# A change to a kernel

A Trainium2 kernel in Tile. Each change is traced through the code before it is run; then its result is given, and at the end why.

## The inputs

From the reference program:

~~~python
D_MODEL = 1024
BATCH = 1
SEQ = 256
DEPTH = 2
RET_HEADS = 4
RET_QK_DIM = D_MODEL // RET_HEADS
RET_V_DIM = 2 * RET_QK_DIM
RET_QK_TOTAL = RET_HEADS * RET_QK_DIM
RET_V_TOTAL = RET_HEADS * RET_V_DIM
RET_IN_COLS = 2 * RET_QK_TOTAL + 2 * RET_V_TOTAL
RET_CHUNK = 128
ROPE_BASE = 10000.0
CONV_WIDTH = 3
D_FF = 7 * D_MODEL // 2
N_EXPERTS = 8
TOP_K = 2
NORM_EPS = 1e-6
kernel_name = "hybrid_retention_shortconv_moe"
_drawn_inputs = setup_inputs
def setup_inputs(seed: int = 0) -> dict:
    key = jax.random.key(seed)
    ks = jax.random.split(key, 24)
    def w(k, shape, fan_in):
        return jax.random.normal(k, shape, jnp.float32) * (fan_in ** -0.5)
    def gain(k):
        return 1.0 + 0.02 * jax.random.normal(k, (D_MODEL,), jnp.float32)
    return {
        "x": jax.random.normal(ks[0], (BATCH, SEQ, D_MODEL), jnp.float32),
        "norm_mix0": gain(ks[1]),
        "ret_w_in": w(ks[2], (D_MODEL, RET_IN_COLS), D_MODEL),
        "ret_w_out": w(ks[3], (RET_V_TOTAL, D_MODEL), RET_V_TOTAL),
        "norm_ffn0": gain(ks[4]),
        "ffn_w_gate": w(ks[5], (D_MODEL, D_FF), D_MODEL),
        "ffn_w_up": w(ks[6], (D_MODEL, D_FF), D_MODEL),
        "ffn_w_down": w(ks[7], (D_FF, D_MODEL), D_FF),
        "norm_mix1": gain(ks[8]),
        "conv_w_in": w(ks[9], (D_MODEL, 3 * D_MODEL), D_MODEL),
        "conv_w": w(ks[10], (CONV_WIDTH, D_MODEL), CONV_WIDTH),
        "conv_w_out": w(ks[11], (D_MODEL, D_MODEL), D_MODEL),
        "norm_ffn1": gain(ks[12]),
        "moe_router": w(ks[13], (D_MODEL, N_EXPERTS), D_MODEL),
        "moe_w_gate": w(ks[14], (N_EXPERTS, D_MODEL, D_FF), D_MODEL),
        "moe_w_up": w(ks[15], (N_EXPERTS, D_MODEL, D_FF), D_MODEL),
        "moe_w_down": w(ks[16], (N_EXPERTS, D_FF, D_MODEL), D_FF),
        "norm_final": gain(ks[17]),
    }
def setup_inputs(seed=0):
    import zlib
    import numpy as np
    out = dict(_drawn_inputs(seed))
    spreads = {}
    factors = {}
    for name, (base, spread) in spreads.items():
        noise = np.random.default_rng([zlib.crc32(name.encode()), seed]).standard_normal(out[name].shape)
        drawn = base * np.exp(spread * noise) if base else spread * noise
        out[name] = __import__('jax').numpy.asarray(drawn.astype(out[name].dtype))
    for name, factor in factors.items():
        out[name] = (out[name] * factor).astype(out[name].dtype)
    return out
~~~

## The kernel

This version passes the check below. Parts that the changes do not touch are left out, as marked.

~~~python
from contextlib import ExitStack
import numpy as np
import concourse.bass as bass
import concourse.tile as tile
from concourse import mybir
F32 = mybir.dt.float32
F32R = mybir.dt.float32r
I32 = mybir.dt.int32
BF16 = mybir.dt.bfloat16
AF = mybir.ActivationFunctionType
OP = mybir.AluOpType
AX = mybir.AxisListType
P = 128
S = 256
D = 1024
NE = 8
NU = 14
EPS = 1e-6
N_DENSE = 90
N_MOE = 3 * NU * NE
NPC = N_DENSE + N_MOE
C_ID, C_COS, C_SIN, C_MASK = 0, 128, 384, 640
C_IOTA, C_LT, C_ONES, C_TRI, C_E = 2176, 2304, 2432, 2560, 2624
C_ALL = 2640
R_BUFS = 14
H_BUFS = 4
L_BUFS = 4
LA = 2
WARM = 6
WARM0 = 8
WARM2 = 3
COUNT_AT = 10
MU = 7
CAP = 96
NG = CAP // 32
def consumption_order():
    order = list(range(N_DENSE))
    for s in range(MU * NE):
        order += [N_DENSE + 6 * s + i for i in range(4)]
        if s:
            order += [N_DENSE + 6 * s - 2, N_DENSE + 6 * s - 1]
    return order + [NPC - 2, NPC - 1]
class Trunk:
    def __init__(self, ctx, tc, w, x, gT, gfin, convw, router, cst, eoh, out):
        self.ctx, self.tc, self.nc = ctx, tc, tc.nc
        self.w, self.x, self.convw, self.gfin = w, x, convw, gfin
        self.router, self.cst, self.eoh, self.out, self.gT_dram = router, cst, eoh, out, gT
        self.order = consumption_order()
        pool = lambda name, bufs, **k: ctx.enter_context(tc.tile_pool(name=name, bufs=bufs, **k))
        self.rawp = pool("raw", R_BUFS)
        self.com = pool("common", 1)
        self.sm = pool("small", 4)
        self.dense = ExitStack()
        pool = lambda name, bufs, **k: self.dense.enter_context(tc.tile_pool(name=name, bufs=bufs, **k))
        self.hp = pool("wh", H_BUFS, side="right")
        self.lp = pool("wl", L_BUFS, side="right")
        self.accp = pool("acc", 4, space=bass.MemoryType.PSUM)
        self.psp = pool("ps", 4, space=bass.MemoryType.PSUM)
        self.raw, self.W = {}, {}
# ... lines 60 to 62 left out
    def moe_pools(self):
        self.dense.close()
        pool = lambda name, **k: self.ctx.enter_context(self.tc.tile_pool(name=name, reuse_waits="tile", **k))
        self.xp = pool("x", bufs=1, side="right")
        self.gup = pool("gu", bufs=4, space=bass.MemoryType.PSUM)
        self.accp = pool("macc", bufs=2, space=bass.MemoryType.PSUM)
        self.psp = pool("mps", bufs=2, space=bass.MemoryType.PSUM)
    def ps(self):
        return self.psp.tile([P, 512], F32, name="ps")
    def bank(self):
        return self.accp.tile([P, 512], F32, name="acc")
    def banks(self):
        return [[self.bank(), self.bank()] for _ in range(2)]
    def dma_next(self, t=None):
        j = self.n_dma
        if j >= NPC:
            return
        if t is None:
            t = self.rawp.tile([P, 2048], F32, name="raw")
        else:
            self.extra.add(j)
        cuts = [slice(0, 2048)]
        if j < 2:
            cuts = [slice(0, 1024), slice(1024, 2048)]
        elif j == NPC - 1:
            cuts = [slice(0, 1024), slice(1024, 2048)]
        for f in cuts:
            self.nc.sync.dma_start(t[:, f], self.w[self.order[j]][:, f])
        self.raw[j] = t
        self.n_dma += 1
    def split_next(self, later=None):
        n = self.n_split
        j, half = divmod(n, 2)
        self.W[n] = h, l = self.hp.tile([P, 1024], F32R, name="wh"), self.lp.tile([P, 1024], F32R, name="wl")
        self.n_split += 1
        r = self.raw[j][:, half * 1024:(half + 1) * 1024]
        self.nc.scalar.activation(h, r, AF.Copy)
        def rest(eng):
            eng.tensor_tensor(l, r, h.bitcast(F32), op=OP.subtract)
            if half:
                self.dma_next()
# ... lines 104 to 107 left out
    def ahead(self, n):
        while self.n_split <= min(n, self.limit):
            self.split_next()
    def get(self, piece, half, nk):
        n = 2 * piece + half
        self.ahead(n + self.la)
        return [t.rearrange("p (k c) -> p k c", k=nk) for t in self.W[n]]
    def mm(self, out, lhsT, rhs, start, stop):
        self.nc.tensor.matmul(out, lhsT, rhs, start=start, stop=stop)
    def split(self, h, l, src, scale=None):
        nc = self.nc
        if scale is None:
            nc.scalar.activation(h, src, AF.Copy)
            nc.vector.tensor_tensor(l, src, h.bitcast(F32), op=OP.subtract)
        else:
            nc.scalar.activation(h, src, AF.Copy, scale=scale)
            nc.vector.scalar_tensor_tensor(l, src, scale, h.bitcast(F32), op0=OP.mult, op1=OP.subtract)
    def splits(self, parts):
        nc = self.nc
        for h, l, src, scale in parts:
            nc.scalar.activation(h, src, AF.Copy, scale=scale)
        for h, l, src, scale in parts:
            nc.vector.scalar_tensor_tensor(l, src, scale, h.bitcast(F32), op0=OP.mult, op1=OP.subtract)
    def setup(self):
        nc = self.nc
        self.h = self.com.tile([P, 2, D], F32, name="h")
        self.ident = self.com.tile([P, 128], F32, name="ident")
        self.gT = self.com.tile([P, 4, 8], F32, name="gT")
        self.mhalf = self.com.tile([P, 1], F32, name="mhalf")
        nc.vector.memset(self.mhalf, -0.5)
        self.junk = self.com.tile([P, 512], BF16, name="junk")
        self.zero = self.com.tile([P, 512], BF16, name="zero")
# ... lines 140 to 143 left out
        for tb in range(2):
# ... lines 145 to 152 left out
    def warm(self, n):
        p = self.ps()
        for _ in range(n):
            self.nc.tensor.matmul(p, self.zero[:, 0:P], self.zero, start=True, stop=True)
    def late_setup(self):
        nc = self.nc
        self.cm = self.com.tile([P, C_ALL - C_IOTA], F32, name="cm")
        self.gR = self.com.tile([P, 8, 8], F32, name="gR")
        nc.scalar.dma_start(self.cm, self.cst[:, C_IOTA:C_ALL])
        nc.scalar.dma_start(self.gR, self.router)
    def new_xT(self):
        return [self.com.tile([P, 8, 256], F32R, name="xT", bufs=3) for _ in range(2)]
    def powr(self, out, src):
        self.nc.gpsimd.tensor_tensor(out, src, self.mhalf, op=OP.pow)
    def stats(self, tb):
        nc = self.nc
        ss = self.sm.tile([P, 4], F32, name="ss")
        for hf in range(2):
            nc.scalar.activation(self.junk, self.h[:, tb, hf * 512:(hf + 1) * 512], AF.Square,
                                 accum_out=ss[:, hf:hf + 1])
        return self.rstd(ss)
    def rstd(self, ss):
        nc = self.nc
        nc.vector.tensor_tensor(ss[:, 2:3], ss[:, 0:1], ss[:, 1:2], op=OP.add)
        nc.vector.tensor_scalar(ss[:, 2:3], ss[:, 2:3], 1.0 / D, EPS, op0=OP.mult, op1=OP.add)
        r = self.sm.tile([P, 1], F32, name="rs")
        self.powr(r, ss[:, 2:3])
        return r
    def to_T(self, n, xT, gi):
        nc = self.nc
        tb, q = divmod(n, 2)
        p = self.ps().rearrange("p (k t) -> p k t", k=4)
        for k in range(4):
            kb = 4 * q + k
            nc.tensor.transpose(p[:, k], self.h[:, tb, kb * P:(kb + 1) * P], self.ident)
        t = slice(tb * P, (tb + 1) * P)
        return lambda: self.splits([(xT[0][:, 4 * q + k, t], xT[1][:, 4 * q + k, t], p[:, k],
                                     self.gT[:, gi, 4 * q + k:4 * q + k + 1]) for k in range(4)])
    def add(self, n, accs):
        tb, hf = divmod(n, 2)
        hs = self.h[:, tb, hf * 512:(hf + 1) * 512]
        self.nc.vector.tensor_tensor(hs, hs, accs[tb][hf], op=OP.add)
    def stationary_w(self, piece, xT, early=False):
        o = self.ps().rearrange("p (j t) -> p j t", j=2)
        for j in range(2):
            W = self.get(piece, j, 8)
# ... lines 199 to 207 left out
    def gate_up(self, piece, x, ntb, mid=None, steps=None, first=2):
        o = [self.ps() for _ in range(ntb)]
        def part(half, tb):
            WH, WL = self.get(piece + half // 2, half % 2, 2)
            for k in range(2):
                kb = 2 * half + k
                self.mm(o[tb], x(0, kb, tb), WH[:, k], kb == 0, False)
                self.mm(o[tb], x(1, kb, tb), WH[:, k], False, False)
            for k in range(2):
                kb = 2 * half + k
                self.mm(o[tb], x(0, kb, tb), WL[:, k], False, kb == 7)
# ... lines 219 to 232 left out
    ALL = ((0, 0), (0, 1), (1, 0), (1, 1))
    def rows(self, piece, y, accs, units, first, last, mid=None):
        for k in range(2):
            if k and mid is not None:
                mid()
            WH, WL = self.get(piece, k, 2)
            for tb, hf in units:
                self.mm(accs[tb][hf], y(0, k, tb), WH[:, hf], first and k == 0, False)
                self.mm(accs[tb][hf], y(1, k, tb), WH[:, hf], False, False)
            for tb, hf in units:
                self.mm(accs[tb][hf], y(0, k, tb), WL[:, hf], False, last and k == 1)
    def finish(self, piece, y, accs, trans, order=(0, 2, 1, 3), hold=1):
# ... lines 245 to 256 left out
    def swiglu(self, pool, o, rs):
        nc = self.nc
        hs = []
        for p, r in zip(o, rs):
            sg = pool.tile([P, 256], F32, name="sg", bufs=len(o))
            nc.scalar.activation(sg, p[:, 0:256], AF.Silu, scale=r)
            h = pool.tile([P, 256], F32, name="hid", bufs=len(o))
            nc.vector.scalar_tensor_tensor(h, p[:, 256:512], r, sg, op0=OP.mult, op1=OP.mult)
            hs.append(h)
        return hs
    def hid_T(self, pool, hs, out=None):
        nc = self.nc
        ntb = len(hs)
        p = self.ps()[:, 0:ntb * 256].rearrange("p (k t) -> p k t", k=2)
        for tb in range(ntb):
            for k in range(2):
                nc.tensor.transpose(p[:, k, tb * P:(tb + 1) * P], hs[tb][:, k * P:(k + 1) * P], self.ident)
        hH, hL = out or [pool.tile([P, 2, ntb * P], F32R, name=n, bufs=ntb) for n in ("hH", "hL")]
        self.split(hH, hL, p)
        return lambda a, k, tb: (hH, hL)[a][:, k, tb * P:(tb + 1) * P]
    def retention(self, base, rp, after):
        nc = self.nc
        xT = self.new_xT()
        cs = rp.tile([P, 2, 256], F32, name="cs")
        ev = [self.to_T(n, xT, 0) for n in range(2)]
        ev[0]()
        accs = self.banks()
# ... lines 284 to 286 left out
        def rotary(o, name):
            a = rp.tile([P, 2, 256], F32, name="tmp", bufs=2)
            b = rp.tile([P, 2, 256], F32, name="tmp", bufs=2)
            nc.vector.tensor_tensor(a, o, cos, op=OP.mult)
            nc.vector.tensor_tensor(b, o, sin, op=OP.mult)
            r = rp.tile([P, 2, 256], F32, name=name)
            nc.vector.tensor_tensor(r[:, 0], a[:, 0], b[:, 1], op=OP.subtract)
            nc.vector.tensor_tensor(r[:, 1], b[:, 0], a[:, 1], op=OP.add)
            return r
        def transpose_o(og):
            oT = self.com.tile([P, 2, 4, 256], F32R, name="xT", bufs=3)
            for tb in range(2):
                p = self.ps().rearrange("p (k t) -> p k t", k=4)
                for k in range(4):
                    nc.tensor.transpose(p[:, k], og[tb][:, k * P:(k + 1) * P], self.ident)
                f = (slice(None), slice(None), slice(tb * P, (tb + 1) * P))
                self.split(oT[:, 0][f], oT[:, 1][f], p)
            return [lambda a, k, tb, q=q: oT[:, a, 2 * q + k, tb * P:(tb + 1) * P] for q in range(2)]
        x = lambda a, kb, tb: xT[a][:, kb, tb * P:(tb + 1) * P]
        at = base
        prev = oT = None
        for hd in range(4):
            mask = rp.tile([P, 384], F32, name="mask")
            nc.scalar.dma_start(mask, self.cst[:, C_MASK + hd * 384:C_MASK + (hd + 1) * 384])
            if hd == 0:
                def step0():
                    self.to_T(2, xT, 0)()
                def step1():
                    ev[1]()
                def step3():
                    self.to_T(3, xT, 0)()
                    nc.scalar.dma_start(cs, self.cst[:, C_COS:C_COS + 512].rearrange("p (a t) -> p a t", a=2))
# ... lines 319 to 321 left out
                for r in rs:
                    r2 = self.sm.tile([P, 1], F32, name="r2")
# ... lines 324 to 333 left out
            vH = rp.tile([P, 2, 512], F32R, name="vH")
            vL = rp.tile([P, 2, 512], F32R, name="vL")
# ... lines 336 to 342 left out
            sH = rp.tile([P, 384], F32R, name="sH")
            sL = rp.tile([P, 384], F32R, name="sL")
            def scores():
                sp = self.ps()
                for d in range(2):
                    self.mm(sp[:, 0:256], kT[:, d, 0:P], qT[:, d], d == 0, d == 1)
                for d in range(2):
                    self.mm(sp[:, 256:384], kT[:, d, P:256], qT[:, d, P:256], d == 0, d == 1)
                sm = rp.tile([P, 384], F32, name="tmp", bufs=2)
                for tb, f in ((0, slice(0, 256)), (1, slice(256, 384))):
                    nc.vector.scalar_tensor_tensor(sm[:, f], sp[:, f], rs[tb], mask[:, f],
                                                   op0=OP.mult, op1=OP.mult)
                self.split(sH, sL, sm)
# ... lines 356 to 358 left out
            for tb in range(2):
                sg = rp.tile([P, 512], F32, name="tmp", bufs=2)
# ... lines 361 to 363 left out
            for tb in range(2):
# ... lines 365 to 371 left out
                ss = self.sm.tile([P, 4], F32, name="ss")
# ... lines 373 to 376 left out
                og = rp.tile([P, 512], F32, name="og", bufs=2)
# ... lines 378 to 388 left out
    def ffn(self, base, fp, xT, after, ev):
        x = lambda a, kb, tb: xT[a][:, kb, tb * P:(tb + 1) * P]
        ev()
        accs = self.banks()
        at = base
        hs = rs = None
        for u in range(NU):
            box = {}
            def mid():
                if hs is not None:
                    box["T"] = self.hid_T(fp, hs)
            if u == 0:
                rs = []
                def step1():
                    self.to_T(3, xT, 1)()
                    rs.append(self.stats(0))
# ... lines 405 to 410 left out
            if u:
                def last():
                    box["last"] = self.hid_T(fp, hs)
                self.rows(at, box["T"], accs, self.ALL, u == 1, False, last if u == NU - 1 else None)
                at += 1
        return self.finish(at, box["last"], accs, after, hold=2)
    def conv(self, base, vp, xT, after, ev):
        nc = self.nc
        wc = vp.tile([P, 8, 3], F32, name="wc")
        nc.scalar.dma_start(wc, self.convw)
        late = [self.to_T(n, xT, 2) for n in (1, 3)]
        for f in [ev] + late:
            f()
        accs = self.banks()
        u = vp.tile([P, 2, 258], F32, name="u")
        nc.vector.memset(u[:, :, 0:2], 0.0)
        c = u[:, :, 2:258]
        rows = vp.tile([P, 2, 256], F32, name="rows")
        r1 = rows[:, 0:1].to_broadcast([P, 2, 256])
        r2 = rows[:, 1:2].to_broadcast([P, 2, 256])
        at = base
        y = None
        parts = lambda yT, ys: self.split(yT[0], yT[1], ys)
        of = lambda yT: lambda a, k, tb: yT[a][:, k, tb * P:(tb + 1) * P]
        for cp in range(4):
# ... lines 436 to 451 left out
            ys = vp.tile([P, 2, 256], F32, name="ysb")
# ... lines 453 to 462 left out
            if cp == 3:
                last = self.com.tile([P, 2, 2, 256], F32R, name="xT", bufs=3)
# ... lines 465 to 469 left out
            y = [vp.tile([P, 2, 256], F32R, name=n) for n in ("yH", "yL")] if cp < 3 else last
        y = of(y)
        return self.finish(at, y, accs, after, (0, 1, 2, 3))
    def plain_T(self, n):
        nc = self.nc
        if n == 0:
            self.tT = self.com.tile([P, 8, 256], F32, name="xT", bufs=3)
        tb, q = divmod(n, 2)
# ... lines 478 to 482 left out
        def ev():
            nc.scalar.activation(self.tT[:, 4 * q:4 * q + 4, tb * P:(tb + 1) * P], p, AF.Copy)
            nc.scalar.activation(tH, h, AF.Copy)
            nc.gpsimd.tensor_tensor(tL, h, tH.bitcast(F32), op=OP.subtract)
            if n == 1:
                self.rs0 = self.stats(0)
        return ev
    def moe(self, base, ev, mp):
        nc, tc = self.nc, self.tc
        cm, gR, tT = self.cm, self.gR, self.tT
        iota, LT, ones = (cm[:, c - C_IOTA:c - C_IOTA + 128] for c in (C_IOTA, C_LT, C_ONES))
# ... lines 494 to 496 left out
        small = lambda name, shape: mp.tile([P] + shape, F32, name=name)
        lg, sel, off, pos, gts = (small(n, [2, 8]) for n in ("lg", "sel", "off", "pos", "gts"))
        rs = []
        pl = [self.bank() for _ in range(2)]
        def logits(tb, q):
            for kb in range(4 * q, 4 * q + 4):
                self.mm(pl[tb][:, 0:8], tT[:, kb, tb * P:(tb + 1) * P], gR[:, kb], kb == 0, kb == 7)
        def select(tb):
# ... lines 505 to 507 left out
            c1 = mp.tile([P, 8, 8], F32, name="c1")
            c2 = mp.tile([P, 8, 8], F32, name="c2")
            rank = mp.tile([P, 8], F32, name="rank")
# ... lines 511 to 517 left out
        def positions():
            self.mm(pp[:, 8:16], LT, sel[:, 1], False, True)
            nc.vector.tensor_scalar(off, sel, -1000.0, 1000.0, op0=OP.mult, op1=OP.add)
            nc.vector.tensor_tensor(pos, off, pp[:, 0:16].rearrange("p (a b) -> p a b", a=2), op=OP.add)
        def one_hot(pr, t):
            nc.vector.tensor_tensor(t, iota[:, None, None, :].to_broadcast([P, 2, 2, P]),
                                    pos[:, :, 2 * pr:2 * pr + 2, None].to_broadcast([P, 2, 2, P]), op=OP.is_equal)
        new_oneh = lambda: mp.tile([P, 2, 2, P], F32R, name="oneh")
        PS = {0: new_oneh()}
        mx = small("mx", [2])
        ex = small("ex", [2, 8])
        def gates1():
            for tb in range(2):
                nc.vector.tensor_scalar(lg[:, tb], lg[:, tb], rs[tb], None, op0=OP.mult)
            nc.vector.tensor_reduce(mx, lg, axis=AX.X, op=OP.max)
            nc.vector.tensor_tensor(ex, lg, mx[:, :, None].to_broadcast([P, 2, 8]), op=OP.subtract)
            nc.gpsimd.tensor_tensor(ex, ebase, ex, op=OP.pow)
        def gates2():
            nc.vector.tensor_tensor(ex, ex, sel, op=OP.mult)
            nc.vector.tensor_reduce(mx, ex, axis=AX.X, op=OP.add)
            nc.vector.reciprocal(mx, mx)
            nc.vector.tensor_tensor(gts, ex, mx[:, :, None].to_broadcast([P, 2, 8]), op=OP.mult)
        fl = small("fl", [2, 8])
        fr = small("fr", [1])
        def overflow1():
            nc.vector.tensor_scalar(fl, pos, CAP - 0.5, None, op0=OP.is_gt)
            nc.vector.tensor_tensor(fl, fl, sel, op=OP.mult)
            nc.vector.tensor_reduce(fr, fl, axis=AX.XY, op=OP.add)
        def overflow2():
            p = self.ps()
            self.mm(p[:, 0:1], ones, fr, True, True)
            self.ovf = mp.tile([P, 1], I32, name="ovf")
            return lambda: nc.vector.tensor_copy(self.ovf, p[:, 0:1])
        PT, XP, GS, RR = {}, {}, {}, {}
        def gather(pr, kb, which=(0, 1)):
            a, b = which[0], which[-1] + 1
            p = self.ps()
            o = p[:, 0:(b - a) * CAP].rearrange("p (e t) -> p e t", t=CAP)
            for tb in range(2):
                for src in (tH, tL):
                    self.mm(o, src[:, tb, kb * P:(kb + 1) * P], PS[pr][:, tb, a:b, 0:CAP],
                            tb == 0 and src is tH, tb == 1 and src is tL)
            if pr not in XP:
                XP[pr] = self.xp.tile([P, 8, 2, CAP], F32, name="X", bufs=2)
            nc.vector.scalar_tensor_tensor(XP[pr][:, kb, a:b], o, self.gT[:, 3, kb:kb + 1], RR[pr][:, a:b],
                                           op0=OP.mult, op1=OP.mult)
        def row_factors(pr):
            p = self.ps()
            o = p[:, 0:2 * CAP].rearrange("p (e t) -> p e t", t=CAP)
            for tb in range(2):
                self.mm(o, rs[tb].to_broadcast([P, P]), PS[pr].bitcast(F32)[:, tb, :, 0:CAP], tb == 0, tb == 1)
            RR[pr] = mp.tile([P, 2, CAP], F32, name="rrow", bufs=2)
            nc.vector.tensor_copy(RR[pr], o)
        def slots(pr):
            t = PS[pr].bitcast(F32)
            p = self.ps()
            for i in range(2):
                for tb in range(2):
                    nc.tensor.transpose(p[:, (2 * i + tb) * P:(2 * i + tb + 1) * P], t[:, tb, i], self.ident)
            PT[pr] = mp.tile([P, 2, 2, P], F32R, name="onehT")
            nc.scalar.activation(PT[pr].rearrange("p e b t -> p (e b t)"), p, AF.Copy)
        def slot_gates(pr):
            t = PS[pr].bitcast(F32)
            p = self.ps()
            for i in range(2):
                e = 2 * pr + i
                for tb in range(2):
                    self.mm(p[:, i:i + 1], t[:, tb, i], gts[:, tb, e:e + 1], tb == 0, tb == 1)
            GS[pr] = mp.tile([P, 2], F32, name="gs", bufs=2)
            nc.vector.tensor_copy(GS[pr], p[:, 0:2])
        Y = {}
        def scale_y(e, accs):
            g = GS[e // 2][0:CAP, e % 2:e % 2 + 1]
            yH, yL = (self.xp.tile([P, D], F32R, name=n) for n in ("yH", "yL"))
            raw = self.xp.tile([P, 768], F32, name="yraw")
            q = self.xp.tile([P, 256], F32, name="yq")
            nc.vector.tensor_copy(raw[CAP:P, 0:512], accs[0][CAP:P, :])
            nc.vector.tensor_copy(raw[CAP:P, 512:768], accs[1][CAP:P, 0:256])
            for i in range(NG):
                nc.scalar.dma_start(q[32 * i:32 * i + 32], raw[CAP:P, 256 * i:256 * i + 256])
            for a, n, at in ((accs[0], 512, 0), (accs[1], 256, 512)):
                f = slice(at, at + n)
                self.split(yH[0:CAP, f], yL[0:CAP, f], a[0:CAP, 0:n], g)
            Y[e] = yH, yL
            def rest():
                self.split(yH[0:CAP, 768:D], yL[0:CAP, 768:D], q[0:CAP], g)
            return rest
        def scatter(e, hf, tb):
            f = slice(hf * 512, (hf + 1) * 512)
            p = self.ps()
            for a in range(2):
                self.mm(p, PT[e // 2][0:CAP, e % 2, tb], Y[e][a][0:CAP, f], a == 0, a == 1)
            nc.vector.tensor_tensor(self.h[:, tb, f], self.h[:, tb, f], p, op=OP.add)
        rs.append(self.rs0)
        logits(0, 0)
        logits(0, 1)
        last = self.plain_T(3)
# ... lines 615 to 619 left out
        for _ in range(2):
            self.dma_next(self.com.tile([P, 2048], F32, name="xT", bufs=3))
# ... lines 622 to 631 left out
        for kb in range(8):
            gather(0, kb, (0,))
        late = {}
        def extras(s):
            e, u = divmod(s, MU)
            pr = e // 2
            if s == 0:
                return {1: gates1}
            if s == 1:
                return {1: gates2}
            if s == 2:
                return {1: overflow1, 2: lambda: overflow2()()}
            if e and u in (1, 2):
                hf = u - 1
                f = {1: lambda: scatter(e - 1, hf, 0), 2: lambda: scatter(e - 1, hf, 1)}
                if u == 1:
                    f[3] = late.pop(e - 1)
                elif e % 2 and pr < 3:
                    def nxt():
                        PS[pr + 1] = new_oneh()
                        one_hot(pr + 1, PS[pr + 1])
                        row_factors(pr + 1)
                    f[3] = nxt
                return f
            if u > 2 and (e == 0 or e % 2 and pr < 3):
                a = (0, (1,)) if e == 0 else (pr + 1, (0, 1))
                f = {q: (lambda kb: lambda: gather(a[0], kb, a[1]))(2 * u - 7 + q) for q in (1, 2)}
                if e == 0 and u == 3:
                    f[3] = lambda: slots(0)
                if e == 0 and u == 4:
                    f[3] = lambda: slot_gates(0)
                return f
            if e and e % 2 == 0 and u == 5:
                return {1: lambda: slots(pr), 2: lambda: slot_gates(pr)}
            return {}
        at = base
        hid = accs = None
        for s in range(MU * NE):
            e, u = divmod(s, MU)
            hooks = extras(s)
            box = {}
            if hid is not None:
                hooks[0] = lambda: box.update(T=self.moe_hid_T(hid))
            if s == COUNT_AT:
                n_over = nc.values_load(self.ovf[0:1, 0:1], min_val=0, max_val=NE * S)
            o = self.moe_gate_up(at, XP[e // 2][:, :, e % 2], hooks)
            at += 4
            new = self.moe_swiglu(o)
            if hid is not None:
                if u == 1:
                    accs = [self.bank(), self.bank()]
                self.moe_down(at, box["T"], accs, (s - 1) % MU)
                at += 2
                if u == 0:
                    late[e - 1] = scale_y(e - 1, accs)
            hid = new
        gfin = self.com.tile([P, D], F32, name="xT", bufs=3)
        nc.sync.dma_start(gfin, bass.AP(tensor=self.gfin.tensor, offset=self.gfin.offset, ap=[[0, P], [1, D]]))
        self.moe_down(at, self.moe_hid_T(hid), accs, MU - 1)
        last = NE - 1
        rest = scale_y(last, accs)
        ss = self.sm.tile([P, 2, 2], F32, name="ss2")
        y = self.com.tile([P, 2, D], F32, name="xT", bufs=3)
        cols = [slice(hf * 512, (hf + 1) * 512) for hf in range(2)]
        def squares(hf):
            for tb in range(2):
                nc.scalar.activation(self.junk, self.h[:, tb, cols[hf]], AF.Square, accum_out=ss[:, tb, hf:hf + 1])
        for tb in range(2):
            scatter(last, 0, tb)
        squares(0)
        rest()
        for tb in range(2):
            nc.gpsimd.tensor_tensor(y[:, tb, cols[0]], self.h[:, tb, cols[0]], gfin[:, cols[0]], op=OP.mult)
        for tb in range(2):
            scatter(last, 1, tb)
        squares(1)
        r = self.sm.tile([P, 2], F32, name="rfin")
        nc.vector.tensor_tensor(r, ss[:, :, 0], ss[:, :, 1], op=OP.add)
        nc.vector.tensor_scalar(r, r, 1.0 / D, EPS, op0=OP.mult, op1=OP.add)
        nc.gpsimd.tensor_tensor(r, r, self.mhalf.to_broadcast([P, 2]), op=OP.pow)
        for tb in range(2):
            for hf in range(2):
                f = y[:, tb, cols[hf]]
                if hf:
                    nc.vector.scalar_tensor_tensor(f, self.h[:, tb, cols[hf]], r[:, tb:tb + 1], gfin[:, cols[hf]],
                                                   op0=OP.mult, op1=OP.mult)
                else:
                    nc.scalar.activation(f, f, AF.Copy, scale=r[:, tb:tb + 1])
                nc.sync.dma_start(self.out[tb * P:(tb + 1) * P, cols[hf]], f)
        self.fallback(n_over, mp, pos, gts, rs, tH, tL, iota)
    def moe_piece(self, at, hook=None):
        if at not in self.extra:
            self.dma_next()
        if hook is not None:
            hook()
    def moe_gate_up(self, at, X, hooks):
        A, B = (self.gup.tile([P, 512], F32, name="gu") for _ in range(2))
        o = (A[:, 0:256], A[:, 256:512], B[:, 0:256])
        for q in range(4):
            w = self.raw[at + q].rearrange("p (k j c) -> p k j c", k=2, j=4)
            for k in range(2):
                kb = 2 * q + k
                for g in range(NG):
                    for j in range(4):
                        self.mm(o[g][32 * j:32 * j + 32], X[:, kb, 32 * g:32 * g + 32], w[:, k, j],
                                kb == 0 and g != 1, kb == 7 and g != 0)
            self.moe_piece(at + q, hooks.get(q))
        return A.rearrange("p (g u c) -> p g u c", g=2, u=2), B[:, 0:256].rearrange("p (g u c) -> p g u c", g=1, u=2)
    def moe_swiglu(self, o):
        nc = self.nc
        sg, hid = (self.xp.tile([P, NG, P], F32, name=n, bufs=2) for n in ("sg", "hid"))
        for p, f in zip(o, (slice(0, 2), slice(2, 3))):
            nc.scalar.activation(sg[:, f], p[:, :, 0], AF.Silu)
            nc.vector.tensor_tensor(hid[:, f], p[:, :, 1], sg[:, f], op=OP.mult)
        return hid
    def moe_hid_T(self, hid):
        p = self.ps()[:, 0:NG * P].rearrange("p (g t) -> p g t", g=NG)
        for g in range(NG):
            self.nc.tensor.transpose(p[:, g], hid[:, g], self.ident)
        T = self.xp.tile([P, NG, P], F32, name="hT", bufs=2)
        self.nc.scalar.activation(T, p, AF.Copy)
        return T
    def moe_down(self, at, T, accs, u):
        for d in range(2):
            w = self.raw[at + d].rearrange("p (k c) -> p k c", k=2)
            for k in range(2):
                j = 2 * d + k
                first, last = u == 0 and j == 0, u == MU - 1 and j == 3
                for r in range(3):
                    o = accs[r // 2][:, r % 2 * 256:r % 2 * 256 + 256]
                    for t in range(4):
                        g, c = (t, r) if t < 3 else (r, 3)
                        self.mm(o[32 * t:32 * t + 32], T[:, g, 32 * j:32 * j + 32], w[:, k, 256 * c:256 * c + 256],
                                first and r != 1, last and r != 0)
            self.moe_piece(at + d)
    def fallback(self, n, mp, pos, gts, rs, tH, tL, iota):
        nc, tc = self.nc, self.tc
        wm = self.w[N_DENSE:NPC].rearrange("(e k) p c -> e k p c", e=NE)
        with tc.If(n > 0):
            for low in range(CAP, S, P):
                self.over(low, wm, mp, pos, gts, rs, tH, tL, iota)
            gf = self.com.tile([P, D], F32, name="xT", bufs=3)
            nc.sync.dma_start(gf, bass.AP(tensor=self.gfin.tensor, offset=self.gfin.offset, ap=[[0, P], [1, D]]))
            for tb in range(2):
                r = self.stats(tb)
                y = self.com.tile([P, D], F32, name="xT", bufs=3)
                nc.vector.scalar_tensor_tensor(y, self.h[:, tb], r, gf, op0=OP.mult, op1=OP.mult)
                nc.sync.dma_start(self.out[tb * P:(tb + 1) * P], y)
    def over(self, low, wm, mp, pos, gts, rs, tH, tL, iota):
        nc, tc = self.nc, self.tc
        with tc.For_i(0, NE, 1) as e:
            oh = mp.tile([P, 2, 8], F32, name="oh")
            for tb in range(2):
                nc.gpsimd.dma_start(oh[:, tb], self.eoh[bass.ds(e, 1)].rearrange("a p c -> p (a c)"))
            col = mp.tile([P, 2, 2], F32, name="col")
            for i, src in enumerate((pos, gts)):
                m = mp.tile([P, 2, 8], F32, name="colm")
# ... lines 789 to 791 left out
            one = mp.tile([P, 2, P], F32, name="oneh")
            for tb in range(2):
                nc.vector.tensor_scalar(one[:, tb], iota, col[:, 0, tb:tb + 1], None, op0=OP.is_equal)
            xT = self.com.tile([P, 16, P], F32, name="xT", bufs=3)
# ... lines 796 to 811 left out
            for tb in range(2):
                self.mm(pg[:, 1:2], one[:, tb], rs[tb], tb == 0, tb == 1)
            gs = mp.tile([P, 2], F32, name="gs", bufs=2)
            nc.vector.tensor_copy(gs, pg[:, 0:2])
            acc = [self.bank(), self.bank()]
            wt = self.com.tile([P, 2048], F32, name="xT", bufs=3)
            hid = self.com.tile([P, 2, 512], F32, name="xT", bufs=3)
            def piece(k):
                nc.sync.dma_start(wt, wm[bass.ds(e, 1), k].rearrange("a p c -> p (a c)"))
                return wt
            for u in range(MU):
                o = [self.gup.tile([P, 512], F32, name="gu") for _ in range(2)]
# ... lines 824 to 849 left out
    def run(self):
        tc = self.tc
        self.setup()
        xT = {}
        def after(gi):
            def f(n):
                if gi not in xT:
                    xT[gi] = self.new_xT()
                return self.to_T(n, xT[gi], gi)
            return f
        pool = lambda name: tc.tile_pool(name=name, bufs=1, reuse_waits="tile")
# ... lines 861 to 865 left out
        self.tH, self.tL = (tp.tile([P, 2, D], F32R, name=n) for n in ("tH", "tL"))
# ... lines 867 to 869 left out
def body(ctx, tc, *args):
    t = Trunk(ctx, tc, *args)
    ctx.enter_context(tc.manual_schedule())
    t.run()
# ... lines 874 to 885 left out
        at = C_MASK + hd * 384
        for jb, cols, o in ((0, i, 0), (1, i[:, P:], 256)):
# ... lines 888 to 901 left out
    def put(m, nkb):
        w[n[0]].reshape(P, nkb, 2048 // nkb)[:] = m.reshape(nkb, P, 2048 // nkb).transpose(1, 0, 2)
        n[0] += 1
    def put2(m):
        w[n[0]].reshape(P, 2, 8, P)[:] = m.reshape(8, P, 2, P).transpose(1, 2, 0, 3)
        n[0] += 1
# ... lines 908 to 919 left out
    def gate_up(g, u, k):
        for q in range(2):
            t = w[n[0]].reshape(P, 4, 2, 256)
            for i, m in enumerate((g, u)):
                t[:, :, i] = m[q * 512:(q + 1) * 512, k * 256:(k + 1) * 256].reshape(4, P, 256).transpose(1, 0, 2)
            n[0] += 1
# ... lines 926 to 948 left out
def kernel(**inputs):
# ... lines 950 to 965 left out
    aps = [nc.dram_tensor("in_" + k, v.shape, F32, kind="ExternalInput").ap() for k, v in ins.items()]
    out = nc.dram_tensor("out_0", (S, D), F32, kind="ExternalOutput").ap()
# ... lines 968 to 972 left out
~~~

## The check

Each version is built for the chip and then run in the instruction-level simulator with its race detector on. The run must end, and the outputs must be finite and agree with the reference within bounds. A version can fail by a data race, a semaphore race, a deadlock, NaN or inf, wrong values, a read of memory that it has not written, or a refusal by the build. The simulator fills memory that was never written with NaN and refuses most reads of bytes that still belong to an earlier tile. Tile gives a tile its slot at its first write; tiles of one tag take their slots in the order in which the code first writes them, while other ready work may be reordered; a deadlock over slots is found when the kernel is built.

## Change 1, to the kernel above

~~~diff
--- before.py
+++ after.py
@@ -64,9 +64,12 @@
         self.dense.close()
         pool = lambda name, **k: self.ctx.enter_context(self.tc.tile_pool(name=name, reuse_waits="tile", **k))
         self.xp = pool("x", bufs=1, side="right")
-        self.gup = pool("gu", bufs=4, space=bass.MemoryType.PSUM)
-        self.accp = pool("macc", bufs=2, space=bass.MemoryType.PSUM)
+        gup = pool("gu", bufs=1, space=bass.MemoryType.PSUM)
+        self.gu = [[gup.tile([P, 512], F32, name=f"gu{i}{j}") for j in "ab"] for i in range(2)]
+        self.macc = [gup.tile([P, 512], F32, name=f"macc{i}") for i in range(2)]
         self.psp = pool("mps", bufs=2, space=bass.MemoryType.PSUM)
+        for t in (self.gu[0][1], self.gu[1][1], self.macc[1]):
+            self.nc.tensor.matmul(t, self.zero[:, 0:P], self.zero, start=True, stop=True)
     def ps(self):
         return self.psp.tile([P, 512], F32, name="ps")
     def bank(self):
@@ -538,16 +541,19 @@
             nc.vector.reciprocal(mx, mx)
             nc.vector.tensor_tensor(gts, ex, mx[:, :, None].to_broadcast([P, 2, 8]), op=OP.mult)
         fl = small("fl", [2, 8])
-        fr = small("fr", [1])
+        fr = small("fr", [9])
         def overflow1():
+            nc.vector.tensor_scalar(fl, pos, 63.5, None, op0=OP.is_gt)
+            nc.vector.tensor_tensor(fl, fl, sel, op=OP.mult)
+            nc.vector.tensor_tensor(fr[:, 0:8], fl[:, 0], fl[:, 1], op=OP.add)
             nc.vector.tensor_scalar(fl, pos, CAP - 0.5, None, op0=OP.is_gt)
             nc.vector.tensor_tensor(fl, fl, sel, op=OP.mult)
-            nc.vector.tensor_reduce(fr, fl, axis=AX.XY, op=OP.add)
+            nc.vector.tensor_reduce(fr[:, 8:9], fl, axis=AX.XY, op=OP.add)
         def overflow2():
             p = self.ps()
-            self.mm(p[:, 0:1], ones, fr, True, True)
-            self.ovf = mp.tile([P, 1], I32, name="ovf")
-            return lambda: nc.vector.tensor_copy(self.ovf, p[:, 0:1])
+            self.mm(p[:, 0:9], ones, fr, True, True)
+            self.ovf = mp.tile([P, 9], I32, name="ovf")
+            nc.vector.tensor_scalar(self.ovf, p[:, 0:9], 0.5, None, op0=OP.is_gt)
         PT, XP, GS, RR = {}, {}, {}, {}
         def gather(pr, kb, which=(0, 1)):
             a, b = which[0], which[-1] + 1
@@ -586,22 +592,54 @@
             GS[pr] = mp.tile([P, 2], F32, name="gs", bufs=2)
             nc.vector.tensor_copy(GS[pr], p[:, 0:2])
         Y = {}
-        def scale_y(e, accs):
-            g = GS[e // 2][0:CAP, e % 2:e % 2 + 1]
-            yH, yL = (self.xp.tile([P, D], F32R, name=n) for n in ("yH", "yL"))
-            raw = self.xp.tile([P, 768], F32, name="yraw")
-            q = self.xp.tile([P, 256], F32, name="yq")
-            nc.vector.tensor_copy(raw[CAP:P, 0:512], accs[0][CAP:P, :])
-            nc.vector.tensor_copy(raw[CAP:P, 512:768], accs[1][CAP:P, 0:256])
-            for i in range(NG):
-                nc.scalar.dma_start(q[32 * i:32 * i + 32], raw[CAP:P, 256 * i:256 * i + 256])
-            for a, n, at in ((accs[0], 512, 0), (accs[1], 256, 512)):
-                f = slice(at, at + n)
-                self.split(yH[0:CAP, f], yL[0:CAP, f], a[0:CAP, 0:n], g)
-            Y[e] = yH, yL
+        def scale_y(e):
+            raw = self.xp.tile([P, NG, 256], F32, name="yraw")
+            y = self.xp.tile([P, D], F32, name="y")
+            nc.vector.tensor_copy(raw[:, 0:2].rearrange("p g c -> p (g c)"), self.macc[0])
+            nc.vector.tensor_copy(raw[:, 2], self.macc[1][:, 0:256])
+            for q in range(4):
+                for g in range(NG):
+                    nc.scalar.dma_start(y[32 * g:32 * g + 32, 256 * q:256 * q + 256], raw[32 * q:32 * q + 32, g])
             def rest():
-                self.split(yH[0:CAP, 768:D], yL[0:CAP, 768:D], q[0:CAP], g)
+                Y[e] = [self.xp.tile([P, D], F32R, name=n) for n in ("yH", "yL")]
+                self.split(Y[e][0][0:CAP], Y[e][1][0:CAP], y[0:CAP], GS[e // 2][0:CAP, e % 2:e % 2 + 1])
             return rest
+        def last_slots(tb):
+            if tb == 0:
+                t = self.com.tile([P, 4, NG, P], F32R, name="xT", bufs=3)
+                PT[8], four = t[:, 0:2], t[:, 2:4]
+                PS[8] = four.bitcast(F32)
+                for i in range(2):
+                    o = PS[3].bitcast(F32)[:, i, 1, 0:CAP].rearrange("p (g t) -> p g t", g=NG)
+                    nc.vector.tensor_copy(four[:, i].rearrange("p g (q t) -> p g q t", q=4),
+                                          o[:, :, None, :].to_broadcast([P, NG, 4, 32]))
+            p = self.ps()
+            for g in range(NG):
+                nc.tensor.transpose(p[:, g * P:(g + 1) * P], PS[8][:, tb, g], self.ident)
+            nc.scalar.activation(PT[8][:, tb], p[:, 0:NG * P].rearrange("p (g t) -> p g t", g=NG), AF.Copy)
+        def last_gates():
+            p = self.ps()
+            for g in range(NG):
+                for tb in range(2):
+                    self.mm(p[:, g:g + 1], PS[8][:, tb, g], gts[:, tb, 7:8], tb == 0, tb == 1)
+            GS[8] = mp.tile([P, NG], F32, name="gs4")
+            nc.vector.tensor_copy(GS[8], p[:, 0:NG])
+        def last_scatter():
+            yH, yL = (self.xp.tile([P, NG, 256], F32R, name=n) for n in ("yH", "yL"))
+            outs = self.gu
+            for tb in range(2):
+                for hf in range(2):
+                    nc.tensor.matmul(outs[tb][hf], self.zero[:, 0:P], self.zero, start=True, stop=False)
+            for g in range(NG):
+                src = self.macc[g // 2][:, g % 2 * 256:g % 2 * 256 + 256]
+                self.split(yH[:, g], yL[:, g], src, GS[8][:, g:g + 1])
+                for tb in range(2):
+                    for i, y in enumerate((yH, yL)):
+                        for q in (0, 2, 1, 3):
+                            f = slice(32 * q, 32 * q + 32)
+                            self.mm(outs[tb][q // 2][:, q % 2 * 256:q % 2 * 256 + 256], PT[8][f, tb, g], y[f, g],
+                                    False, g == NG - 1 and i == 1 and q % 2 == 1)
+            return outs
         def scatter(e, hf, tb):
             f = slice(hf * 512, (hf + 1) * 512)
             p = self.ps()
@@ -635,37 +673,35 @@
         def extras(s):
             e, u = divmod(s, MU)
             pr = e // 2
+            f = {}
             if s == 0:
-                return {1: gates1}
-            if s == 1:
-                return {1: gates2}
-            if s == 2:
-                return {1: overflow1, 2: lambda: overflow2()()}
-            if e and u in (1, 2):
-                hf = u - 1
-                f = {1: lambda: scatter(e - 1, hf, 0), 2: lambda: scatter(e - 1, hf, 1)}
-                if u == 1:
-                    f[3] = late.pop(e - 1)
-                elif e % 2 and pr < 3:
-                    def nxt():
-                        PS[pr + 1] = new_oneh()
-                        one_hot(pr + 1, PS[pr + 1])
-                        row_factors(pr + 1)
-                    f[3] = nxt
-                return f
-            if u > 2 and (e == 0 or e % 2 and pr < 3):
+                f = {1: gates1}
+            elif s == 1:
+                f = {1: gates2, 2: overflow1}
+            elif s == 2:
+                f = {1: overflow2}
+            elif u == 1:
+                f = {2: late.pop(e - 1), 3: lambda: scatter(e - 1, 0, 0)}
+            elif u == 2:
+                f = {1: lambda: scatter(e - 1, 0, 1), 2: lambda: scatter(e - 1, 1, 0), 3: lambda: scatter(e - 1, 1, 1)}
+            elif u in (3, 4, 5) and (e == 0 or e % 2 and pr < 3):
                 a = (0, (1,)) if e == 0 else (pr + 1, (0, 1))
-                f = {q: (lambda kb: lambda: gather(a[0], kb, a[1]))(2 * u - 7 + q) for q in (1, 2)}
-                if e == 0 and u == 3:
-                    f[3] = lambda: slots(0)
-                if e == 0 and u == 4:
-                    f[3] = lambda: slot_gates(0)
-                return f
-            if e and e % 2 == 0 and u == 5:
-                return {1: lambda: slots(pr), 2: lambda: slot_gates(pr)}
-            return {}
+                def nxt():
+                    PS[pr + 1] = new_oneh()
+                    one_hot(pr + 1, PS[pr + 1])
+                    row_factors(pr + 1)
+                if e and u == 3:
+                    f[1] = nxt
+                for i in range(2 if u == 3 else 3):
+                    kb = {3: 0, 4: 2, 5: 5}[u] + i
+                    f[i + 2 if u == 3 else i + 1] = (lambda kb: lambda: gather(a[0], kb, a[1]))(kb)
+            elif u == 6 and e % 2 == 0:
+                f = {1: lambda: slots(pr), 2: lambda: slot_gates(pr)}
+            elif e == NE - 1 and u == 5:
+                f = {1: lambda: last_slots(0), 2: lambda: last_slots(1), 3: last_gates}
+            return f
         at = base
-        hid = accs = None
+        hid = None
         for s in range(MU * NE):
             e, u = divmod(s, MU)
             hooks = extras(s)
@@ -673,38 +709,41 @@
             if hid is not None:
                 hooks[0] = lambda: box.update(T=self.moe_hid_T(hid))
             if s == COUNT_AT:
-                n_over = nc.values_load(self.ovf[0:1, 0:1], min_val=0, max_val=NE * S)
-            o = self.moe_gate_up(at, XP[e // 2][:, :, e % 2], hooks)
-            at += 4
-            new = self.moe_swiglu(o)
+                n_over = nc.values_load(self.ovf[0:1, 8:9], min_val=0, max_val=1)
+            X = XP[e // 2][:, :, e % 2]
+            self.moe_gate_up(at, X, s, (0, 1), hooks)
+            late_gu = lambda: self.moe_gate_up(at, X, s, (2,), {})
             if hid is not None:
-                if u == 1:
-                    accs = [self.bank(), self.bank()]
-                self.moe_down(at, box["T"], accs, (s - 1) % MU)
-                at += 2
-                if u == 0:
-                    late[e - 1] = scale_y(e - 1, accs)
-            hid = new
+                d = at + 4
+                self.moe_down(d, box["T"], (s - 1) % MU, (0, 1))
+                late_down = lambda: self.moe_down(d, box["T"], (s - 1) % MU, (2,))
+                late_down()
+            late_gu()
+            for i in range(4 if hid is None else 6):
+                self.moe_piece(at + i)
+            at += 4 if hid is None else 6
+            hid = self.moe_swiglu(s)
+            if e and u == 0:
+                late[e - 1] = scale_y(e - 1)
         gfin = self.com.tile([P, D], F32, name="xT", bufs=3)
         nc.sync.dma_start(gfin, bass.AP(tensor=self.gfin.tensor, offset=self.gfin.offset, ap=[[0, P], [1, D]]))
-        self.moe_down(at, self.moe_hid_T(hid), accs, MU - 1)
-        last = NE - 1
-        rest = scale_y(last, accs)
+        T = self.moe_hid_T(hid)
+        self.moe_down(at, T, MU - 1, (0, 1, 2))
         ss = self.sm.tile([P, 2, 2], F32, name="ss2")
         y = self.com.tile([P, 2, D], F32, name="xT", bufs=3)
         cols = [slice(hf * 512, (hf + 1) * 512) for hf in range(2)]
         def squares(hf):
             for tb in range(2):
                 nc.scalar.activation(self.junk, self.h[:, tb, cols[hf]], AF.Square, accum_out=ss[:, tb, hf:hf + 1])
-        for tb in range(2):
-            scatter(last, 0, tb)
-        squares(0)
-        rest()
-        for tb in range(2):
-            nc.gpsimd.tensor_tensor(y[:, tb, cols[0]], self.h[:, tb, cols[0]], gfin[:, cols[0]], op=OP.mult)
-        for tb in range(2):
-            scatter(last, 1, tb)
-        squares(1)
+        outs = last_scatter()
+        for hf in range(2):
+            for tb in range(2):
+                hs = self.h[:, tb, cols[hf]]
+                nc.vector.tensor_tensor(hs, hs, outs[tb][hf], op=OP.add)
+            squares(hf)
+            if hf == 0:
+                for tb in range(2):
+                    nc.gpsimd.tensor_tensor(y[:, tb, cols[0]], self.h[:, tb, cols[0]], gfin[:, cols[0]], op=OP.mult)
         r = self.sm.tile([P, 2], F32, name="rfin")
         nc.vector.tensor_tensor(r, ss[:, :, 0], ss[:, :, 1], op=OP.add)
         nc.vector.tensor_scalar(r, r, 1.0 / D, EPS, op0=OP.mult, op1=OP.add)
@@ -719,27 +758,27 @@
                     nc.scalar.activation(f, f, AF.Copy, scale=r[:, tb:tb + 1])
                 nc.sync.dma_start(self.out[tb * P:(tb + 1) * P, cols[hf]], f)
         self.fallback(n_over, mp, pos, gts, rs, tH, tL, iota)
-    def moe_piece(self, at, hook=None):
+    def moe_piece(self, at):
         if at not in self.extra:
             self.dma_next()
-        if hook is not None:
-            hook()
-    def moe_gate_up(self, at, X, hooks):
-        A, B = (self.gup.tile([P, 512], F32, name="gu") for _ in range(2))
+    def moe_gate_up(self, at, X, s, groups, hooks):
+        A, B = self.gu[s % 2]
         o = (A[:, 0:256], A[:, 256:512], B[:, 0:256])
         for q in range(4):
             w = self.raw[at + q].rearrange("p (k j c) -> p k j c", k=2, j=4)
             for k in range(2):
                 kb = 2 * q + k
-                for g in range(NG):
+                for g in groups:
                     for j in range(4):
                         self.mm(o[g][32 * j:32 * j + 32], X[:, kb, 32 * g:32 * g + 32], w[:, k, j],
                                 kb == 0 and g != 1, kb == 7 and g != 0)
-            self.moe_piece(at + q, hooks.get(q))
-        return A.rearrange("p (g u c) -> p g u c", g=2, u=2), B[:, 0:256].rearrange("p (g u c) -> p g u c", g=1, u=2)
-    def moe_swiglu(self, o):
-        nc = self.nc
-        sg, hid = (self.xp.tile([P, NG, P], F32, name=n, bufs=2) for n in ("sg", "hid"))
+            if q in hooks:
+                hooks[q]()
+    def moe_swiglu(self, s):
+        nc = self.nc
+        A, B = self.gu[s % 2]
+        o = (A.rearrange("p (g u c) -> p g u c", g=2, u=2), B[:, 0:256].rearrange("p (g u c) -> p g u c", g=1, u=2))
+        sg, hid = (self.xp.tile([P, NG, P], F32, name=n, bufs=b) for n, b in (("sg", 1), ("hid", 2)))
         for p, f in zip(o, (slice(0, 2), slice(2, 3))):
             nc.scalar.activation(sg[:, f], p[:, :, 0], AF.Silu)
             nc.vector.tensor_tensor(hid[:, f], p[:, :, 1], sg[:, f], op=OP.mult)
@@ -751,19 +790,17 @@
         T = self.xp.tile([P, NG, P], F32, name="hT", bufs=2)
         self.nc.scalar.activation(T, p, AF.Copy)
         return T
-    def moe_down(self, at, T, accs, u):
+    def moe_down(self, at, T, u, groups):
         for d in range(2):
-            w = self.raw[at + d].rearrange("p (k c) -> p k c", k=2)
+            w = self.raw[at + d].rearrange("p (k q c) -> p k q c", k=2, q=4)
             for k in range(2):
                 j = 2 * d + k
                 first, last = u == 0 and j == 0, u == MU - 1 and j == 3
-                for r in range(3):
-                    o = accs[r // 2][:, r % 2 * 256:r % 2 * 256 + 256]
-                    for t in range(4):
-                        g, c = (t, r) if t < 3 else (r, 3)
-                        self.mm(o[32 * t:32 * t + 32], T[:, g, 32 * j:32 * j + 32], w[:, k, 256 * c:256 * c + 256],
-                                first and r != 1, last and r != 0)
-            self.moe_piece(at + d)
+                for g in groups:
+                    o = self.macc[g // 2][:, g % 2 * 256:g % 2 * 256 + 256]
+                    for q in range(4):
+                        self.mm(o[32 * q:32 * q + 32], T[:, g, 32 * j:32 * j + 32], w[:, k, q],
+                                first and g != 1, last and g != 0)
     def fallback(self, n, mp, pos, gts, rs, tH, tL, iota):
         nc, tc = self.nc, self.tc
         wm = self.w[N_DENSE:NPC].rearrange("(e k) p c -> e k p c", e=NE)
@@ -813,14 +850,14 @@
                 self.mm(pg[:, 1:2], one[:, tb], rs[tb], tb == 0, tb == 1)
             gs = mp.tile([P, 2], F32, name="gs", bufs=2)
             nc.vector.tensor_copy(gs, pg[:, 0:2])
-            acc = [self.bank(), self.bank()]
+            acc = self.macc
             wt = self.com.tile([P, 2048], F32, name="xT", bufs=3)
             hid = self.com.tile([P, 2, 512], F32, name="xT", bufs=3)
             def piece(k):
                 nc.sync.dma_start(wt, wm[bass.ds(e, 1), k].rearrange("a p c -> p (a c)"))
                 return wt
             for u in range(MU):
-                o = [self.gup.tile([P, 512], F32, name="gu") for _ in range(2)]
+                o = self.gu[0]
                 for q in range(4):
                     t = piece(6 * u + q).rearrange("p (k j i c) -> p k j i c", k=2, j=4, i=2)
                     for k in range(2):
~~~

### Trace

1. The diff, hunk by hunk.
- moe_pools: the rotating pools "gu" (4) and "macc" (2) become six fixed PSUM tiles `self.gu[i][j]`, `self.macc[i]`, plus three zero matmuls; `self.accp` is no longer reassigned; "mps" is unchanged.
- overflow1/2: `fr` and `ovf` grow to 9 columns; `ovf` becomes a 0/1 flag.
- scale_y: copies `macc` to `yraw` [P,3,256], 12 DMAs into `y` [P,D], split deferred to `rest`. New last_slots, last_gates, last_scatter (tags xT, gs4, yH, yL; banks `self.gu`).
- extras: hooks move to other steps.
- main loop: gate_up and down are split into groups (0,1) and (2,); `moe_piece` moves to the end of the step.
- tail: `last_scatter` results are added into `h`.
- moe_gate_up, moe_swiglu: fixed banks `self.gu[s % 2]`; `sg` bufs 1.
- moe_down: group g in columns, output chunk q in quadrant q.
- over: `acc = self.macc`, `o = self.gu[0]`.

2. PSUM total after moe_pools: 4 gu + 2 macc tags with one slot each, plus 2 "mps", gives 8 banks, as before (4+2+2). The total fits exactly, with no bank to spare.

3. Which pool does `bank()` use after moe_pools? `bank()` is `self.accp.tile([P, 512], F32, name="acc")`. In `__init__`, `self.accp = pool("acc", 4, ...)` is entered through `self.dense.enter_context`. `moe_pools` begins with `self.dense.close()`, which exits that pool. The passing code then set `self.accp = pool("macc", bufs=2, ...)`; the diff deletes that line. From moe_pools on, `self.accp` names a closed pool.

4. Does anything still call `bank()` there? In `moe`, untouched by the diff: `pl = [self.bank() for _ in range(2)]`, written by `logits` through `self.mm(pl[tb][:, 0:8], ...)`. The diff replaced two other uses (`accs = [self.bank(), self.bank()]` in the loop, `acc = ...` in `over`) and left this one. The outcome turns on whether `moe_pools()` runs before the `pl` line. The call site is left out (run, and lines 494-496, 615-631 of moe).

5. Testing the order against the printed lines.
- Case A, moe_pools runs first: `pl` is asked of a closed pool, while the 8 banks are all given to gu, macc and mps. Either the released pool rejects the tile or a ninth bank is needed; both stop the build.
- Case B, moe_pools runs later inside `moe`: `pl` comes from the dense "acc" pool, with `logits` done before the close. The printed `last = self.plain_T(3)` inside `moe`, after `logits(0, 0)` and `logits(0, 1)`, shows that the tail of conv's `finish(..., (0, 1, 2, 3))` is carried into `moe` and overlapped with routing. Lines 620-621 allocate extra weight tiles, and lines 622-631 precede `gather(0, kb, (0,))`, the first use of `self.xp`, which moe_pools creates. `moe` receives `mp` as an argument but `xp` is made separately. That separation fits a call in 615-631. With `accp` at bufs 4, conv's `accs` hold all four slots until their `add`; `pl[0]` takes a slot at its first write in `logits(0, 0)`, after earlier adds release one.
Case A is therefore not shown by the printed lines; the suspicion stays open, with case B supported by the late first use of `xp`.

6. Flags in moe_gate_up. Bank A: kb=0, g=0, j=0..3 carry start, clearing bits per quadrant; g=1 (columns 256:512) has start False and overwrites on clear bits. As the Trainium skill's page "PSUM — Partial Sum Buffer" states, start clears the whole bank on the written quadrants only. Bank B, g=2, now runs after all of (0,1), with its own start at kb=0. Sums unchanged. moe_down likewise: `first and g != 1`, g=0 before g=1 in macc[0], g=2 in macc[1]. Steps s=1..7 accumulate expert 0 with u'=0..6; `scale_y(0)` at s=7 reads macc; s=8 restarts it, ordered by the tile dependency.

7. Layout of moe_down and scale_y. `w[:, k, q]` is columns 256q:256q+256, the same bytes as before. macc[g//2] partition 32q+t holds token 32g+t, chunk q. The DMA moves `raw[32q:32q+32, g]` to `y[32g:32g+32, 256q:...]`; all of `y[0:96]` is written by 12 disjoint DMAs, and `rest` reads `y[0:CAP]` only. Correct.

8. Hook timing. `slot_gates(0)` at s=6 writes GS[0]; `rest` for expert 0 runs at s=8, hook 2, before `scatter(0,0,0)` at hook 3. For e=0, gathers of which=(1,) cover kb 0,1 (u=3), 2..4, 5..7 before s=7. For e=1, `nxt` at u=3 follows `slots(0)` and `slot_gates(0)` at s=6, the last readers of PS[0], so the single oneh slot frees. `slots(1)` at s=20 follows the scatters of expert 1 at s=15,16, so onehT frees. `ovf` is written at s=2, loaded at s=10, column 8. At e=7, u=5: pr=3 fails the gather branch and reaches last_slots.

9. Weight slots. A step now holds 6 raw pieces to its end; 14 slots plus 2 extra cover them. `moe_piece` is called once per consumed piece, as before. No cycle.

10. xT tag, 3 slots. Two extra weight tiles and `tT` are released early. Then `t` (last_slots, live to last_scatter), `gfin`, `y`: three live. `y` is first written after last_scatter. The fallback comes after all three are released. `t` is 4·3·128·4 = 6 KiB, under the 8 KiB slot.

11. SBUF in `xp`: `y` 4096 replaces `yq` 1024 (+3072), `sg` drops 1536: net +1536 bytes, plus small tiles. The total cannot be formed.

12. last_scatter, PE against PE. The zero matmul with start writes the whole bank and sets its bits; later matmuls add. The operands `PT[8][f, tb, g]` and `y[f, g]` start at partition 32q, so each q is a row tile. Order 0,2,1,3: q=0 writes `outs[tb][0][:, 0:256]`, q=2 `outs[tb][1]`, q=1 `outs[tb][0][:, 256:512]`, q=3 `outs[tb][1]`. All outputs span 128 partitions. Row tile 0 and row tile 32 write the same bank and quadrants, one instruction apart. The Trainium skill's page "PSUM — Partial Sum Buffer" states that different row tiles may not access one bank at once and that software must synchronise them; its page "TensorE: Matmul & The Clock Gate" measures four row tiles starting about 4 ns apart while each lasts N=256 columns. Tile gives two TensorE instructions queue order only, and here both write one tile. No line puts a wait between q=0 and q=1, or q=2 and q=3, nor between q=1 and the next trip's q=0. Interleaving the banks does not separate them. This is a bank conflict on every schedule.

13. Values there are otherwise right: `four` repeats the 32 slots four times, so the transpose gives partition 32q+t the row of slot 32g+t, matching macc and GS[8]. The `self.gu` tiles are free after the last swiglu read. float32r operands on a 32-row tile with full column span: the Trainium skill does not say they are refused.

14. Weighing. A build refusal from step 5 would come first but depends on the unseen call site, and SBUF growth is small. The row-tile conflict of step 12 stands in printed lines whichever way step 5 falls. The forecast is a PSUM bank conflict in `last_scatter`, with a build refusal second.

Verdict before the run: it fails with a data race (chance of passing: 27 in 100).

### Result

The version failed with a data race.

~~~text
PsumBankConflict: PSUM bank conflict (core 0): PE WRITE(gu0a_4743) and the earlier PE WRITE(gu0a_4743) both use PSUM bank 0, partitions 0-31, and nothing orders them: the earlier instruction is PE instruction #11415 and engine PE is only synchronized with PE instructions through #11402. PSUM collision: two Tensor Engine matmuls from different row tiles (stationary operands at SBUF partitions 0 and 32, tiling mode 32x128) write the same PSUM bank quadrant (partitions 0-127 and 0-127) without ordering. The PE array runs different row tiles of one tiling mode concurrently; on trn2 this is NRT error 1004 (PSUM_COLLISION) at 4 or more fp32 columns per matmul and silently wrong sums at 1-2 columns.
Prior Instruction I-14777 :  PE Matmult wait:S[Activation_49]>=519 out=[dt.float32@gu0a_4743_set:[[512, 128], [1, 256]]] in=[dt.float32r@yH_14769_set:[[768, 32], [1, 256]], dt.float32r@xT_14415_set:[[1536, 32], [1, 128]]] start_tensor_calc=False stop_tensor_calc=False tile_size=(32, 128) tile_position=(0, 0) 
Current Instruction I-14779 :  PE Matmult out=[dt.float32@gu0a_4743_set+256:[[512, 128], [1, 256]]] in=[dt.float32r@yH_14769_set+24576:[[768, 32], [1, 256]], dt.float32r@xT_14415_set+49152:[[1536, 32], [1, 128]]] start_tensor_calc=False stop_tensor_calc=False tile_size=(32, 128) tile_position=(32, 0) 
~~~

## Trying a fix

Step 12 found this fault. `gu0a` is `outs[0][0]`: the prior I-14777 is q = 0, tile position (0, 0), and the current I-14779 is q = 1 at offset +256, tile position (32, 0). A repair must give each of the four row tiles its own bank.

~~~diff
--- before.py
+++ after.py
@@ -627,8 +627,7 @@
         def last_scatter():
             yH, yL = (self.xp.tile([P, NG, 256], F32R, name=n) for n in ("yH", "yL"))
-            outs = self.gu
-            for tb in range(2):
-                for hf in range(2):
-                    nc.tensor.matmul(outs[tb][hf], self.zero[:, 0:P], self.zero, start=True, stop=False)
+            outs = [b for pair in self.gu for b in pair]
+            for o in outs:
+                nc.tensor.matmul(o, self.zero[:, 0:P], self.zero, start=True, stop=False)
             for g in range(NG):
                 src = self.macc[g // 2][:, g % 2 * 256:g % 2 * 256 + 256]
@@ -638,6 +637,6 @@
                         for q in (0, 2, 1, 3):
                             f = slice(32 * q, 32 * q + 32)
-                            self.mm(outs[tb][q // 2][:, q % 2 * 256:q % 2 * 256 + 256], PT[8][f, tb, g], y[f, g],
-                                    False, g == NG - 1 and i == 1 and q % 2 == 1)
+                            self.mm(outs[q][:, tb * 256:tb * 256 + 256], PT[8][f, tb, g], y[f, g],
+                                    False, g == NG - 1 and i == 1 and tb == 1)
             return outs
         def scatter(e, hf, tb):
@@ -738,7 +737,7 @@
         outs = last_scatter()
         for hf in range(2):
-            for tb in range(2):
-                hs = self.h[:, tb, cols[hf]]
-                nc.vector.tensor_tensor(hs, hs, outs[tb][hf], op=OP.add)
+            for q in (2 * hf, 2 * hf + 1):
+                hs = self.h[:, :, 256 * q:256 * q + 256]
+                nc.vector.tensor_tensor(hs, hs, outs[q].rearrange("p (t c) -> p t c", t=2), op=OP.add)
             squares(hf)
             if hf == 0:
~~~

Bank q now holds only chunk q, with token block tb in columns 256·tb, so every 32-row matmul into a bank comes from row tile 32q. The bank count stays four, and the adds read the same chunks back. The zero matmuls span all 128 rows, and I-14777 following one was not reported. The remaining risks are a wrong value in the last expert or a fault in the fallback that the stop hid; the layout, recounted, gives neither. Chance of passing: 86 in 100.

The patched version passed the check.

The run confirms that with one `gu` bank per row tile the race is gone and the values agree; the patched version was not run on a chip. The patch cures the fault and keeps all of the change: four banks, four adds, no added wait. The cause's "must give each of the four row tiles its own bank" is too strong: a wait between the conflicting matmuls would also order them. No other printed place needs mending.

## Why change 1 failed

The Trainium skill's page "PSUM — Partial Sum Buffer" decides the case: different row tiles may not write one bank and quadrant at once. It measured error 1004 at 4 or more columns; these matmuls write 256, so a chip would be harmed too. Before the change, `scatter` contracted `0:CAP` from partition 0 for every expert, and the 32-wide MoE matmuls are column tiles, which may share a bank.

The trace in hindsight. Step 12 decided it, naming q=0 and q=1 on one bank. Step 9 is false in one detail: the `moe_down` after the loop no longer calls `moe_piece` for the last two pieces. That did no harm, since the patched version passed with it. In step 12 the 256 columns are this kernel's; the four-row-tile measurement it cites was taken at N=512.

Step 5 rested on the left-out call site of `moe_pools`, and step 11 on a space total that could not be formed. The kernel built and ran up to `last_scatter`, so both doubts are settled: `pl = [self.bank() for _ in range(2)]` stands unchanged in the patched version. The message also settles step 13's doubt, since float32r operands on a (32, 128) tile were accepted. The slot and gate layout of step 13 holds: the patched version keeps it and its outputs agree with the reference.

To carry over. When a change adds matmuls whose operands are partition slices with different starts (row tiles), list the PSUM bank and quadrants each one writes. Two row tiles of one tiling mode on one bank and quadrant need separate PSUM tiles, a wait or an explicit drain; disjoint columns or an interleaved issue order do not separate them.
